# A change to a kernel

A Trainium2 kernel in Tile for eight cores. Each change is traced through the code before it is run; then its result is given, and at the end why.

## The inputs

From the reference program:

~~~python
D_MODEL = 1024
BATCH = 1
SEQ = 512
DEPTH = 1
D_FF = 2816
MLSTM_HEADS = 4
MLSTM_DQK = 128
MLSTM_DV = 256
MLSTM_CHUNK = 64
CONV_WIDTH = 4
FOX_HEADS = 16
FOX_DH = 64
FOX_BLOCK = 128
N_MOD = 9
EPS = 1e-6
MLSTM_QK = MLSTM_HEADS * MLSTM_DQK
MLSTM_V = MLSTM_HEADS * MLSTM_DV
FOX_W = FOX_HEADS * FOX_DH
MIX_SPLITS = (MLSTM_QK, MLSTM_QK, MLSTM_V, MLSTM_V, MLSTM_HEADS, MLSTM_HEADS, FOX_W, FOX_W, FOX_W, FOX_HEADS, D_MODEL, D_MODEL)
MIX_WIDTH = 2 * MLSTM_QK + 2 * MLSTM_V + 2 * MLSTM_HEADS + 3 * FOX_W + FOX_HEADS + 2 * D_MODEL
kernel_name = "hybrid_mlstm_fox_macaron_adaln"
_drawn_inputs = setup_float32
def setup_float32(seed: int = 0) -> dict:
    key = jax.random.key(0)
    ks = jax.random.split(key, 24)
    f32 = jnp.float32
    L = DEPTH
    D = D_MODEL
    def nrm(k, shape, scale):
        return jax.random.normal(k, shape, f32) * scale
    def gain(k, shape):
        return 1.0 + 0.05 * jax.random.normal(k, shape, f32)
    offs = _mix_offsets()
    b_mix = nrm(ks[9], (L, MIX_WIDTH), 0.02)
    b_mix = b_mix.at[:, offs[5]:offs[6]].add(jnp.linspace(3.0, 6.0, MLSTM_HEADS))
    b_mix = b_mix.at[:, offs[9]:offs[10]].add(jnp.linspace(2.0, 7.0, FOX_HEADS))
    return {
        "x": nrm(ks[0], (BATCH, SEQ, D), 1.0),
        "c": nrm(ks[1], (BATCH, D), 1.0),
        "w_ada": nrm(ks[2], (L, D, N_MOD * D), 0.5 * D ** -0.5),
        "b_ada": nrm(ks[3], (L, N_MOD * D), 0.02),
        "ffn1_norm_g": gain(ks[4], (L, D)),
        "ffn1_w_in": nrm(ks[5], (L, D, 2 * D_FF), D ** -0.5),
        "ffn1_w_out": nrm(ks[6], (L, D_FF, D), D_FF ** -0.5),
        "mix_norm_g": gain(ks[7], (L, D)),
        "w_mix": nrm(ks[8], (L, D, MIX_WIDTH), D ** -0.5),
        "b_mix": b_mix,
        "conv_w": nrm(ks[10], (L, CONV_WIDTH, 2 * MLSTM_QK), CONV_WIDTH ** -0.5),
        "conv_b": nrm(ks[11], (L, 2 * MLSTM_QK), 0.02),
        "mlstm_norm_g": gain(ks[12], (L, MLSTM_HEADS, MLSTM_DV)),
        "fox_q_norm_g": gain(ks[13], (L, FOX_HEADS, FOX_DH)),
        "fox_k_norm_g": gain(ks[14], (L, FOX_HEADS, FOX_DH)),
        "w_branch_a": nrm(ks[15], (L, MLSTM_V, D), MLSTM_V ** -0.5),
        "w_branch_b": nrm(ks[16], (L, FOX_W, D), FOX_W ** -0.5),
        "w_out": nrm(ks[17], (L, D, D), D ** -0.5),
        "ffn2_norm_g": gain(ks[18], (L, D)),
        "ffn2_w_in": nrm(ks[19], (L, D, 2 * D_FF), D ** -0.5),
        "ffn2_w_out": nrm(ks[20], (L, D_FF, D), D_FF ** -0.5),
    }
def setup_float32(seed=0):
    import zlib
    import numpy as np
    out = dict(_drawn_inputs(seed))
    spreads = {}
    factors = {'b_ada': 3.69,
     'ffn1_norm_g': 7.629,
     'mix_norm_g': 8.0,
     'conv_b': 64.0,
     'mlstm_norm_g': 44.7,
     'fox_q_norm_g': 8.0,
     'fox_k_norm_g': 8.0,
     'ffn2_norm_g': 7.689,
     'conv_w': 3.448}
    for name, (base, spread) in spreads.items():
        noise = np.random.default_rng([zlib.crc32(name.encode()), seed]).standard_normal(out[name].shape)
        drawn = base * np.exp(spread * noise) if base else spread * noise
        out[name] = __import__('jax').numpy.asarray(drawn.astype(out[name].dtype))
    for name, factor in factors.items():
        out[name] = (out[name] * factor).astype(out[name].dtype)
    return out
def setup_inputs():
    return {k: jnp.asarray(v).astype(jnp.bfloat16) for k, v in setup_float32(0).items()}
~~~

## The kernel

This version passes the check below. Parts that the changes do not touch are left out, as marked.

~~~python
import math
import concourse.bass as bass
from concourse import mybir
from concourse.masks import make_identity
BF = mybir.dt.bfloat16
HF = mybir.dt.float16
F32 = mybir.dt.float32
U32 = mybir.dt.uint32
I32 = mybir.dt.int32
AF = mybir.ActivationFunctionType
OP = mybir.AluOpType
AX = mybir.AxisListType
# ... lines 13 to 17 left out
HT = 256
# ... lines 19 to 25 left out
def kernel(tc, ins, outs):
    nc = tc.nc
    out = outs[0]
    pe, ve, sc, gp, sp = nc.tensor, nc.vector, nc.scalar, nc.gpsimd, nc.sync
    with (
        tc.sbuf_pool(name="wts", bufs=1) as wp,
        tc.sbuf_pool(name="keep", bufs=1) as kp,
        tc.sbuf_pool(name="tmp", bufs=2) as tp,
# ... lines 34 to 43 stand in the diff
            with tc.collective(replica_groups=GROUPS, shared_outs=[dst], sems=1, stream=stream) as cc:
                pat = {"rearrange": "R p S f -> S p R f"} if a2a else pat or {"repeat": "R p f -> S p R f"}
                inc = cc.remote_dma_broadcast_einops(dst, src, remote_sem=cc.sems[0], **pat)
                cc.wait_inc(cc.sems[0], inc, acquire=[dst])
        SYNC = mybir.DependencyInfo(mybir.DependencyClass.Sync, mybir.DependencyReason.DATA)
        big = []
        def bulk(dst, src, after=None):
            ins_ = sp.dma_start(out=dst, in_=src)
            if len(big) >= BULK:
                tc.add_manual_dep(ins_.ins, big[-BULK].ins.name, SYNC, reason="bulk loads in flight")
            if after is not None:
                tc.add_manual_dep(ins_.ins, after.ins.name, SYNC, reason="late loads")
            big.append(ins_)
            return ins_
        ones = kp.tile([128, 256], BF, name="ones")
        ve.memset(ones[:], 1.0)
        pid = sp.partition_id()
        vpid = ve.partition_id()
        vc = kp.tile([8, 128], BF, name="vc")
        v1 = kp.tile([128, 128], BF, name="v1")
        v2 = kp.tile([128, 128], BF, name="v2")
        xt = [kp.tile([128, 1024], BF, name=f"xt{t}") for t in range(4)]
# ... lines 66 to 74 stand in the diff
        def load_ada(name, first, per, after=None):
            t = wp.tile([128, 8, per * 128], BF, name=name, tag=name if per == 2 else "wa")
            src = wada[:, :, bass.ds(pid * (per * 128) + first * 128, per * 128)]
# ... lines 78 to 87 stand in the diff
        def load_w_out(n):
            t = wp.tile([128, 3, 1024], BF, name="wo_" + n)
            for ci, (c0, m) in enumerate(CH):
# ... lines 91 to 99 stand in the diff
            sp.dma_start(out=xo_row[32 * h:32 * h + 32, :], in_=ins["x"][0, bass.ds(pid * 32 + h * HT, 32), :])
        wa2 = load_ada("wa2", 16, 3)
        wmix = ins["w_mix"][0].rearrange("(k p) c -> p k c", p=128)
        bmix = ins["b_mix"]
        wT = wp.tile([128, 8, 4, 128], BF, name="wT")
# ... lines 105 to 119 left out
        sp.dma_start(out=v2[0:4, :], in_=ins["conv_w"][0, :, bass.ds(hid * 128, 128)])
        sp.dma_start(out=v2[4:8, :], in_=ins["conv_w"][0, :, bass.ds(hid * 128 + 512, 128)])
        sp.dma_start(out=cbw[0:1, 0, :], in_=ins["conv_b"][0:1, bass.ds(hid * 128, 128)])
        sp.dma_start(out=cbw[0:1, 1, :], in_=ins["conv_b"][0:1, bass.ds(hid * 128 + 512, 128)])
        for j, c0 in enumerate((col_qm, col_km, col_ga, col_gb)):
            sp.dma_start(out=v2[8 + j:9 + j, :], in_=bmix[0:1, bass.ds(c0, 128)])
        for j, n in enumerate(("fox_q_norm_g", "fox_k_norm_g")):
            sp.dma_start(out=v2[12 + j:13 + j, :],
                         in_=ins[n].rearrange("a h d -> a (h d)")[0:1, bass.ds(pid * 128, 128)])
        for j, c0 in enumerate((col_qm, col_km)):
            for k in range(0, 8, 4):
                bulk(wT[:, k:k + 4, j, :], wmix[:, k:k + 4, bass.ds(c0, 128)])
        for o, c0, n in ((512, col_qf, 128), (640, col_kf, 128), (0, col_v, 256), (256, col_o, 128), (384, col_vf, 128)):
            for k in range(0, 8, 4):
                bulk(wK[:, k:k + 4, o:o + n], wmix[:, k:k + 4, bass.ds(c0, n)])
            sp.dma_start(out=bK[0:1, o:o + n], in_=bmix[0:1, bass.ds(c0, n)])
        gm = kp.tile([128, 128], BF, name="gm")
        sp.dma_start(out=gm[:], in_=ins["mlstm_norm_g"].rearrange("a h d -> a (h d)")[0:1, bass.ds(pid * 128, 128)]
                     .broadcast_to([128, 128]))
        for j, c0 in ((2, col_ga), (3, col_gb)):
            for k in range(0, 8, 4):
                bulk(wT[:, k:k + 4, j, :], wmix[:, k:k + 4, bass.ds(c0, 128)])
        def warm(n):
# ... lines 143 to 151 stand in the diff
        ve.memset(onesf[:], 1.0)
        negf = kp.tile([128, 128], F32, name="negf")
        ve.memset(negf[:], -1.0)
        zerof = kp.tile([128, 256], F32, name="zerof")
        ve.memset(zerof[:], 0.0)
        def rsqrt(v, shape, name):
            p, n = shape
# ... lines 159 to 163 left out
            ve.tensor_scalar(out=y[:p].bitcast(I32), in0=y[:p].bitcast(I32), scalar1=-1.0, scalar2=float(0x5F3759DF),
                             op0=OP.mult, op1=OP.add)
            ve.tensor_tensor(out=t[:p], in0=y[:p], in1=y[:p], op=OP.mult)
            ve.tensor_tensor(out=t[:p], in0=t[:p], in1=v, op=OP.mult)
            ve.scalar_tensor_tensor(out=w[:p], in0=t[:p], scalar=-10.0 / 3, in1=t[:p], op0=OP.add, op1=OP.mult)
# ... lines 169 to 175 stand in the diff
        csil = kp.tile([128, 8], BF, name="csil")
        chalf = kp.tile([128, 8], F32, name="chalf")
# ... lines 178 to 191 stand in the diff
        def ada_mod(every, first, per):
            ve.tensor_tensor(out=mod[:, first:first + 8 * per], in0=every[:].rearrange("p a b -> p (a b)"),
                             in1=v1t[:, first:first + 8 * per], op=OP.add)
        def scale_of(first, row, name):
            t = kp.tile([128, 8], F32, name=name)
            ve.scalar_tensor_tensor(out=t[:], in0=mod[:, first:first + 8], scalar=1.0, in1=v1t[:, row:row + 8],
                                    op0=OP.add, op1=OP.mult)
            return t
        def gate_of(first, mul, name):
# ... lines 201 to 215 stand in the diff
            sq = tp.tile([128, 1024], BF, name="xsq", tag="rcv")
            ve.tensor_tensor_reduce(out=sq[:], in0=xt[2 * h + 1][:], in1=xt[2 * h + 1][:], scale=1.0, scalar=0.0,
                                    op0=OP.mult, op1=OP.add, accum_out=ss[:, 1:2])
            ve.tensor_scalar(out=ss[:], in0=ss[:], scalar1=1.0 / 1024, scalar2=EPS, op0=OP.mult, op1=OP.add)
            rs = rsqrt(ss[:], [128, 2], f"x{h}")
            dgs = []
            for j in range(2):
# ... lines 223 to 247 stand in the diff
                        pe.matmul(ps[:n, j * HT:(j + 1) * HT], lhsT=wi[:, k, j, c0:c0 + n], rhs=rhs(k),
                                  start=(k == 0), stop=(k == 7))
                    if j == 0:
                        continue
                    th = tp.tile([128, HT], F32, name="th", tag="th")
                    sc.activation(out=th[:n], in_=ps[:n, 0:HT], func=AF.Tanh, scale=0.5)
                    ve.scalar_tensor_tensor(out=th[:n], in0=th[:n], scalar=1.0, in1=ps[:n, 0:HT], op0=OP.add,
                                            op1=OP.mult)
                    ve.scalar_tensor_tensor(out=hid_t[:n, ci, :], in0=th[:n], scalar=1.0 / 16, in1=ps[:n, HT:2 * HT],
                                            op0=OP.mult, op1=OP.mult)
            return hid_t
# ... lines 259 to 261 left out
        def scatter(h, terms, name):
            send = tp.tile([128, 8, 8, 32], BF, name="snd_" + name, tag="snd")
            for c2 in range(4):
                ps = mmt()
# ... lines 266 to 271 left out
                if c2 % 2:
                    sc.activation(out=dst, in_=src, func=AF.Copy)
# ... lines 274 to 278 left out
        def add_sum(h, recv, gate, out, name):
            ps = pv.tile([128, HT], F32, name="sum_" + name, tag="av")
            for r in range(8):
                pe.matmul(ps[:], lhsT=ident[:], rhs=recv[:, r, :], start=(r == 0), stop=(r == 7))
            t = tp.tile([128, 8, 32], F32, name="nt", tag="nt")
            ve.tensor_tensor(out=t[:], in0=ps[:].rearrange("p (c i) -> p c i", c=8),
                             in1=gate[:].unsqueeze(2).broadcast_to([128, 8, 32]), op=OP.mult)
            ve.tensor_tensor(out=out, in0=t[:].rearrange("p c i -> p (c i)"), in1=resv[h], op=OP.add)
        def norm_gather(h, A, sh, name, token_major=False):
# ... lines 288 to 294 stand in the diff
            ve.tensor_tensor(out=u[:], in0=res_, in1=A.unsqueeze(2).broadcast_to([128, 8, 32]), op=OP.mult)
            v = tp.tile([128, 32], F32, name="nv", tag="nv")
            ve.tensor_scalar(out=v[:], in0=st[:], scalar1=1.0 / 1024, scalar2=EPS, op0=OP.mult, op1=OP.add)
            rs = rsqrt(v[:], [128, 32], name)
            ve.scalar_tensor_tensor(out=u[:], in0=rs.unsqueeze(1).broadcast_to([128, 8, 32]), scalar=RS, in1=u[:],
                                    op0=OP.mult, op1=OP.mult)
            us = tp.tile([128, HT], HF, name="us", tag="us")
            usv = us[:].rearrange("p (i c) -> p c i", c=8) if token_major else us[:].rearrange("p (c i) -> p c i", c=8)
            ve.tensor_tensor(out=usv, in0=u[:], in1=sh.unsqueeze(2).broadcast_to([128, 8, 32]), op=OP.add)
            ua = kp.tile([128, 8, HT], HF, name="ua_" + name, tag=(f"u13{h}", f"u2{h}")[token_major])
            exchange(ua[:], us[:], f"h{h}")
            if token_major:
# ... lines 307 to 330 stand in the diff
        diag = kp.tile([128, 8, 128], BF, name="diag")
        for j in range(8):
            sc.activation(out=diag[:, j, :], in_=ident[:], func=AF.Copy, scale=v2t[:, j:j + 1])
        hb = kp.tile([128, 2], F32, name="hb")
        ve.tensor_scalar(out=hb[:], in0=v2t[:, 10:12], scalar1=0.5, scalar2=None, op0=OP.mult)
        gq = kp.tile([128, 1], F32, name="gq")
        ve.tensor_scalar(out=gq[:], in0=v2t[:, 12:13], scalar1=0.125, scalar2=None, op0=OP.mult)
        maskq = kp.tile([128, 128], BF, name="maskq")
        gp.memset(maskq[:], 0.0)
        gp.affine_select(out=maskq[:], in_=maskq[:], compare_op=OP.is_ge, fill=NEG, base=0,
                         pattern=[[-1, 128]], channel_multiplier=1)
        maskk = kp.tile([128, 128], BF, name="maskk")
        gp.memset(maskk[:], 0.0)
        gp.affine_select(out=maskk[:], in_=maskk[:], compare_op=OP.is_ge, fill=NEG, base=0,
                         pattern=[[1, 128]], channel_multiplier=-1)
        sel = kp.tile([128, 4], F32, name="sel")
        ve.tensor_tensor(out=sel[:], in0=ident[:, 0:4], in1=ident[:, 64:68], op=OP.add)
        wG = kp.tile([128, 9, 128], BF, name="wG")
        ve.memset(wG[:], 0.0)
        gp.tensor_copy(out=wG[:, 0:8, 32:33], in_=graw[:, 0:8, 1:2])
        gp.tensor_copy(out=wG[:, 0:8, 96:97], in_=graw[:, 0:8, 0:1])
        gp.tensor_copy(out=wG[:, 0:8, 64:68], in_=graw[:, 0:8, 2:3].broadcast_to([128, 8, 4]))
        gp.tensor_copy(out=wG[:, 0:8, 0:4], in_=graw[:, 0:8, 3:4].broadcast_to([128, 8, 4]))
        gp.tensor_copy(out=wG[0:1, 8, 32:33], in_=graw[0:1, 8, 1:2])
        gp.tensor_copy(out=wG[0:1, 8, 96:97], in_=graw[0:1, 8, 0:1])
        gp.tensor_copy(out=wG[0:1, 8, 64:68], in_=graw[0:1, 8, 2:3].broadcast_to([1, 4]))
        gp.tensor_copy(out=wG[0:1, 8, 0:4], in_=graw[0:1, 8, 3:4].broadcast_to([1, 4]))
        zc = [kp.tile([128, 3 + 512], BF, name=f"zc{j}") for j in range(2)]
        qk = [kp.tile([128, 512], BF, name=f"qk{j}") for j in range(2)]
        Q = [kp.tile([128, 512], HF, name=f"Q{j}") for j in range(2)]
        K = [kp.tile([128, 512], HF, name=f"K{j}") for j in range(2)]
        for j in range(2):
            gp.memset(zc[j][:, 0:3], 0.0)
        gp.memset(Q[0][64:68, :], 1.0)
        gp.memset(Q[0][64:65, :], 0.0)
        gp.memset(Q[1][0:64, :], 0.0)
        gp.memset(Q[1][0:4, :], 1.0)
        gp.memset(Q[1][0:1, :], 0.0)
        gp.memset(K[1][0:64, :], 0.0)
        KR = (slice(0, 68), slice(0, 128))
        vm = kp.tile([128, 4, 257], HF, name="vm")
        vf = kp.tile([128, 4, 2, 65], HF, name="vf")
        gp.memset(vm[:, :, 256:257], 1.0)
        gp.memset(vf[:, :, :, 64:65], 1.0)
        so = kp.tile([128, 4, 128], HF, name="so")
        tg = kp.tile([128, 2, 512], HF, name="tg")
        Frow = kp.tile([128, 512], F32, name="Frow")
# ... lines 378 to 393 stand in the diff
            ls = t1.tile([128, HT], F32, name="gls", tag="gls")
            ve.scalar_tensor_tensor(out=ls[:], in0=zi[:], scalar=0.0, in1=na[:], op0=OP.min, op1=OP.subtract)
            ini = 0.0 if h == 0 else Frow[:, HT - 1:HT]
            ve.tensor_tensor_scan(out=Frow[:, hs], data0=ls[:], data1=zerof[:], initial=ini, op0=OP.add, op1=OP.add)
            a = t1.tile([128, HT], F32, name="ga", tag="ga")
            r = slice(32, 33)
            ve.tensor_tensor(out=a[r], in0=zi[96:97], in1=Frow[r, hs], op=OP.subtract)
# ... lines 401 to 403 left out
            hi = t1.tile([128, HT], HF, name="ghi", tag="ghi")
            e = t1.tile([128, HT], HF, name="ge", tag="ge")
            d = t1.tile([128, HT], F32, name="gd", tag="gd")
            ve.tensor_scalar(out=hi[P], in0=Frow[P, hs], scalar1=-1.0, scalar2=None, op0=OP.mult)
            ve.scalar_tensor_tensor(out=d[P], in0=Frow[P, hs], scalar=-1.0, in1=hi[P], op0=OP.mult, op1=OP.subtract)
            ve.tensor_scalar(out=e[P], in0=hi[P], scalar1=sel[P, 1:2], scalar2=sel[P, 0:1], op0=OP.mult, op1=OP.add)
            for j, rr in ((0, slice(64, 68)), (1, slice(0, 4))):
                ve.scalar_tensor_tensor(out=K[j][rr, hs], in0=d[rr], scalar=sel[rr, 2:3], in1=e[rr],
                                        op0=OP.mult, op1=OP.add)
# ... lines 413 to 419 stand in the diff
                pe.matmul(pcol[:, j:j + 1], lhsT=a[r, js], rhs=onesf[r, 0:1], start=True, stop=True)
                pe.matmul(pcol[:, 2 + j:3 + j], lhsT=Frow[r, hj], rhs=onesf[r, 0:1], start=True, stop=False)
                pe.matmul(pcol[:, 2 + j:3 + j], lhsT=Mrow[r, hj], rhs=onesf[r, 0:1], start=False, stop=True)
            ve.tensor_scalar(out=acol[:, 2 * h:2 * h + 2], in0=pcol[:, 0:2], scalar1=math.log(0.25 / math.sqrt(128.0)),
                             scalar2=None, op0=OP.add)
            sc.activation(out=emc[:, 2 * h:2 * h + 2], in_=pcol[:, 2:4], func=AF.Exp, scale=-1.0)
        def project_qk(h):
            u = u2[h]
            ps = mmt()
# ... lines 429 to 432 left out
            for j in range(2):
                sc.activation(out=zc[j][:, 3 + h * HT:3 + (h + 1) * HT], in_=ps[:, j * HT:(j + 1) * HT],
                              func=AF.Identity, bias=v2t[:, 8 + j:9 + j])
        fox = [None, None]
        def project_tok(h, tt):
            u = u2[h]
# ... lines 439 to 442 left out
            p2, p1 = mmt(), mmt()
            first = None
            for ps_, c0, n in ((p2, 512, 256), (p1, 0, 512)):
                for k in range(8):
                    i_ = pe.matmul(ps_[:, 0:n], lhsT=u[:, tt * 128:(tt + 1) * 128, k], rhs=wK[:, k, c0:c0 + n],
                                   start=(k == 0), stop=False)
                    first = first or i_
                pe.matmul(ps_[:, 0:n], lhsT=ones[:, 0:128], rhs=bK[:, c0:c0 + n], start=False, stop=True)
            sq = tp.tile([128, 256], F32, name="fsq", tag="fsq")
            sc.activation(out=sq[:], in_=p2[:, 0:256], func=AF.Square)
            zf = tp.tile([128, 256], F32, name="zf", tag="zf")
            sc.activation(out=zf[:], in_=p2[:, 0:256], func=AF.Copy)
            ve.tensor_reduce(out=ss[:, tt, :], in_=sq[:].rearrange("p (a d) -> p a d", a=4), axis=AX.X, op=OP.add)
            qkn.append(zf)
            to = tp.tile([128, 128], HF, name="to", tag="to")
            sc.activation(out=to[:], in_=p1[:, 256:384], func=AF.Tanh, scale=0.5)
            sc.activation(out=vf[:, T, :, 0:64], in_=p1[:, 384:512].rearrange("p (a d) -> p a d", a=2), func=AF.Copy)
# ... lines 460 to 462 left out
        def project_conv(h):
            hs = slice(h * HT, (h + 1) * HT)
            for j in range(2):
                ps = mmt()
# ... lines 467 to 469 left out
                pe.matmul(ps[:, 0:HT], lhsT=cbw[:, j, :], rhs=ones[:], start=False, stop=True)
                th = tp.tile([128, HT], BF, name="cth2", tag="cth2")
                sc.activation(out=th[:], in_=ps[:, 0:HT], func=AF.Tanh, scale=0.5)
                ve.scalar_tensor_tensor(out=qk[j][:, hs], in0=th[:], scalar=1.0, in1=ps[:, 0:HT], op0=OP.add,
                                        op1=OP.mult)
        def project_gg(h):
            u = u2[h]
            hs = slice(h * HT, (h + 1) * HT)
            ps = mmt()
# ... lines 479 to 482 left out
            for j in range(2):
                sc.activation(out=tg[:, j, hs], in_=ps[:, j * HT:(j + 1) * HT], func=AF.Tanh, scale=0.5,
                              bias=hb[:, j:j + 1])
        def fox_qk(h):
            hs = slice(h * HT, (h + 1) * HT)
            ss, qkn = fox[h]
            v = tp.tile([128, 8], F32, name="fv", tag="fv")
            ve.tensor_scalar(out=v[:], in0=ss[:].rearrange("p a b -> p (a b)"), scalar1=1.0 / 64, scalar2=EPS,
                             op0=OP.mult, op1=OP.add)
            rs = rsqrt(v[:], [128, 8], f"fx{h}")
            pt = pc.tile([128, 2, HT], HF, name="pt", tag="sc")
            for tt in range(2):
                xq = tp.tile([128, 4, 64], HF, name="xq", tag="xq")
                ve.scalar_tensor_tensor(out=xq[:], in0=rs[:, 4 * tt:4 * tt + 4].unsqueeze(2).broadcast_to([128, 4, 64]),
                                        scalar=RS, in1=qkn[tt][:].rearrange("p (a d) -> p a d", a=4),
                                        op0=OP.mult, op1=OP.mult)
                for j in range(2):
                    pe.transpose(pt[:, j, tt * 128:(tt + 1) * 128],
                                 xq[:, 2 * j:2 * j + 2, :].rearrange("p a d -> p (a d)"), identh[:])
            for j, rr in ((0, slice(0, 64)), (1, slice(64, 128))):
                sc.activation(out=K[j][rr, hs], in_=pt[rr, 1, :], func=AF.Copy, scale=v2t[rr, 13:14])
            for j, rr in ((0, slice(0, 64)), (1, slice(64, 128))):
                ve.tensor_scalar(out=Q[j][rr, hs], in0=pt[rr, 0, :], scalar1=gq[rr], scalar2=None, op0=OP.mult)
        mcs, pTs, fTs, ys_ = [None] * 2, [None] * 2, [None] * 2, [None] * 2
        def fox_max(h):
            mc = mcs[h] = tp.tile([128, 4], HF, name="mc", tag="mc")
            for j in range(2):
                for tt in range(2):
                    T = 2 * h + tt
                    n = (T + 1) * 128
                    ps = pc.tile([128, 512], F32, name="s1", tag="sc")
                    pe.matmul(ps[:, 0:n], lhsT=Q[j][KR[j], T * 128:(T + 1) * 128], rhs=K[j][KR[j], 0:n],
                              start=True, stop=False)
                    pe.matmul(ps[:, n - 128:n], lhsT=ident[:], rhs=maskq[:], start=False, stop=True)
                    ve.tensor_reduce(out=mc[:, 2 * j + tt:2 * j + tt + 1], in_=ps[:, 0:n], axis=AX.X, op=OP.max,
                                     negate=True)
        def mlstm_scores(h):
            r = slice(32, 33)
            nb = 2 * h + 2
            bc = mmt("bc")
# ... lines 523 to 525 left out
            pe.matmul(bc[:, 0:128], lhsT=ident[:], rhs=maskk[:], start=False, stop=False)
            pe.matmul(bc[:, 384:512], lhsT=ident[:], rhs=maskk[:], start=False, stop=True)
            pT = pTs[h] = []
            for s in range(nb):
                d = tp.tile([128, HT], BF, name="dm", tag="dm")
                ps = pc.tile([128, 512], F32, name="s2", tag="sc")
# ... lines 532 to 540 left out
                sc.activation(out=dst, in_=src, func=AF.Exp, bias=acol[:, s:s + 1])
                pe.matmul(ps[:, lo:HT], lhsT=qk[1][:, s * 128:(s + 1) * 128], rhs=qk[0][:, h * HT + lo:(h + 1) * HT],
                          start=True, stop=True)
                p = t1.tile([128, HT], BF, name=f"pm{s}", tag=f"pm{s}")
                ve.tensor_tensor(out=p[:, lo:HT], in0=ps[:, lo:HT], in1=d[:, lo:HT], op=OP.mult)
# ... lines 546 to 552 stand in the diff
                ve.tensor_copy(out=Q[j][r0:r0 + 1, hs], in_=pr[r0:r0 + 1, :])
        def mlstm_values(h):
            y = ys_[h] = tp.tile([128, 2, 256], HF, name="y", tag="y")
            av = []
            for tt in range(2):
                ps = pv.tile([128, 512], F32, name="av", tag="av")
# ... lines 559 to 562 left out
                av.append(ps)
            den = tp.tile([128, 2], F32, name="den", tag="den")
            for tt in range(2):
                ve.tensor_copy(out=den[:, tt:tt + 1], in_=av[tt][:, 256:257])
# ... lines 567 to 571 left out
            for tt in range(2):
                sq = tp.tile([128, 256], BF, name="hsq", tag="hsq")
                sc.activation(out=sq[:], in_=av[tt][:, 0:256], func=AF.Square, scale=cc[:, tt:tt + 1],
# ... lines 575 to 578 left out
            for tt in range(2):
                ve.scalar_tensor_tensor(out=y[:, tt, 0:128], in0=av[tt][:, bass.ds(own, 128)], scalar=cc[:, tt:tt + 1],
                                        in1=so[:, 2 * h + tt, :], op0=OP.mult, op1=OP.mult)
        def fox_scores(h):
            fT = fTs[h] = [[], []]
            for j in range(2):
                for s in range(2 * h + 2):
                    lo = 128 if s == 2 * h + 1 else 0
                    ps = pc.tile([128, 512], F32, name="s3", tag="sc")
                    pe.matmul(ps[:, lo:HT], lhsT=K[j][KR[j], s * 128:(s + 1) * 128],
                              rhs=Q[j][KR[j], h * HT + lo:(h + 1) * HT], start=True, stop=(s < 2 * h))
                    if s >= 2 * h:
                        pe.matmul(ps[:, lo:lo + 128], lhsT=ident[:], rhs=maskk[:], start=False, stop=True)
                    p = t1.tile([128, HT], BF, name=f"pf{j}{s}", tag=f"pf{j}{s}")
                    sc.activation(out=p[:, lo:HT], in_=ps[:, lo:HT], func=AF.Exp)
                    fT[j].append(p)
        def fox_values(h):
# ... lines 596 to 602 stand in the diff
                                  start=(s == 0), stop=(s == T))
                rc = tp.tile([128, 2], F32, name="rc", tag="rc")
                ve.reciprocal(out=rc[:], in_=ps[:, :, 64])
                ve.tensor_tensor(out=y[:, tt, 128:256].rearrange("p (a d) -> p a d", a=2), in0=ps[:, :, 0:64],
                                 in1=rc[:].unsqueeze(2).broadcast_to([128, 2, 64]), op=OP.mult)
        def gather_y(h):
            y = ys_[h]
            yt = pc.tile([128, 2, HT], HF, name="yt", tag="sc")
            for j in range(2):
                for tt in range(2):
                    pe.transpose(yt[:, j, tt * 128:(tt + 1) * 128], y[:, tt, j * 128:(j + 1) * 128], identh[:])
            ys = tp.tile([128, 512], HF, name="ys", tag="ys")
            ve.tensor_copy(out=ys[:], in_=yt[:].rearrange("p a b -> p (a b)"))
            ya = kp.tile([128, 8, 512], HF, name=f"ya{h}")
            exchange(ya[:], ys[:], f"h{h}")
            return ya
        def merge(h, ya):
            hs = slice(h * HT, (h + 1) * HT)
            ps = mmt()
            for j in range(2):
                for k in range(8):
                    pe.matmul(ps[:, j * HT:(j + 1) * HT], lhsT=wbr[:, j, k, :], rhs=ya[:, k, j * HT:(j + 1) * HT],
                              start=(k == 0), stop=(k == 7))
            m0 = tp.tile([128, HT], F32, name="m0", tag="m0")
            m1 = tp.tile([128, HT], F32, name="m1", tag="m1")
            mg = tp.tile([128, HT], HF, name="mg", tag="mg")
            ve.scalar_tensor_tensor(out=m0[:], in0=tg[:, 0, hs], scalar=1.0, in1=ps[:, 0:HT], op0=OP.add, op1=OP.mult)
            ve.scalar_tensor_tensor(out=m1[:], in0=tg[:, 1, hs], scalar=1.0, in1=ps[:, HT:512], op0=OP.add, op1=OP.mult)
            ve.tensor_tensor(out=mg[:], in0=m0[:], in1=m1[:], op=OP.add)
            return mg
        def merge_out(h, mg):
            return scatter(h, lambda c: [(wout[:, c * 128:(c + 1) * 128], mg[:])], f"mg{h}")
        def finish(h, recv):
            x3 = tp.tile([128, HT], BF, name="x3", tag="x3")
            add_sum(h, recv, G3, x3[:], f"f2{h}")
            pt = pc.tile([32, 1024], BF, name="ot", tag="sc")
            for c in range(8):
                pe.transpose(pt[:, c * 128:(c + 1) * 128], x3[:, c * 32:(c + 1) * 32], ident[:])
            os_ = tp.tile([32, 1024], BF, name="os", tag="snd")
            ve.tensor_copy(out=os_[:, 0:512], in_=pt[:, 0:512])
            sc.activation(out=os_[:, 512:1024], in_=pt[:, 512:1024], func=AF.Copy)
            oa = dp.tile([HT, 1024], BF, name=f"oa{h}")
# ... lines 645 to 651 stand in the diff
        wbr = wp.tile([128, 2, 8, 128], BF, name="wbr")
        for j, n in enumerate(("w_branch_a", "w_branch_b")):
            src = ins[n][0].rearrange("(k p) c -> p k c", p=128)
            for k in range(0, 8, 4):
                bulk(wbr[:, j, k:k + 4, :], src[:, k:k + 4, bass.ds(pid * 128, 128)])
        wout = wp.tile([128, 1024], BF, name="wout")
# ... lines 658 to 708 stand in the diff
~~~

## The check

Each version is built for the chip and then run in the instruction-level simulator with its race detector on. The run must end, and the outputs must be finite and agree with the reference within bounds. A version can fail by a data race, a semaphore race, a deadlock, NaN or inf, wrong values, a read of memory that it has not written, or a refusal by the build. The simulator fills memory that was never written with NaN and refuses most reads of bytes that still belong to an earlier tile. Tile gives a tile its slot at its first write; tiles of one tag take their slots in the order in which the code first writes them, while other ready work may be reordered; a deadlock over slots is found when the kernel is built.

## Change 1, to the kernel above

~~~diff
--- before.py
+++ after.py
@@ -34,10 +34,21 @@
         tc.sbuf_pool(name="rows", bufs=1) as t1,
         tc.tile_pool(name="dram", bufs=1, space=bass.MemoryType.DRAM) as dp,
         tc.psum_pool(name="pmm", bufs=3) as pm,
-        tc.psum_pool(name="psc", bufs=3) as pc,
+        tc.psum_pool(name="psc", bufs=2) as pc,
         tc.psum_pool(name="pav", bufs=2) as pv,
-        tc.manual_schedule(engines={mybir.EngineType.PE}),
+        tc.psum_pool(name="psm", bufs=3) as pq,
     ):
+        PE_ONLY = {mybir.EngineType.PE}
+        ALL3 = {mybir.EngineType.PE, mybir.EngineType.DVE, mybir.EngineType.Activation}
+        def small(shape, dt, name):
+            t = pq.tile([128, 160], F32, name=name, tag="sm")
+            if dt != F32:
+                t = t[:].bitcast(dt)
+            n = 1
+            for i in shape[1:]:
+                n *= i
+            t = t[0:shape[0], 0:n]
+            return t if len(shape) == 2 else t.rearrange("p (a b) -> p a b", a=shape[1])
         def mmt(name="mm"):
             return pm.tile([128, 512], F32, name=name, tag="mm")
         def exchange(dst, src, stream, a2a=False, pat=None):
@@ -66,9 +77,11 @@
         sc.dma_start(out=vc[:], in_=ins["c"][0].rearrange("(k p) -> k p", p=128))
         for t in range(2):
             sc.dma_start(out=xt[t][:], in_=ins["x"][0, t * 128:(t + 1) * 128, :])
-        sc.dma_start(out=v1[0:72, :], in_=ins["b_ada"][0].rearrange("(k p) -> k p", p=128))
+        ident = kp.tile([128, 128], BF, name="ident")
+        make_identity(nc, ident[:])
+        gp.dma_start(out=v1[0:72, :], in_=ins["b_ada"][0].rearrange("(k p) -> k p", p=128))
         for i, n in enumerate(("ffn1_norm_g", "mix_norm_g", "ffn2_norm_g")):
-            sc.dma_start(out=v1[72 + 8 * i:80 + 8 * i, :], in_=ins[n][0].rearrange("(k p) -> k p", p=128))
+            gp.dma_start(out=v1[72 + 8 * i:80 + 8 * i, :], in_=ins[n][0].rearrange("(k p) -> k p", p=128))
         hid = nc.s_assert_within(pid >> 1, 0, 3, skip_runtime_bounds_check_because="core index is below 8")
         own = nc.s_assert_within((vpid & 1) * 128, 0, 128, skip_runtime_bounds_check_because="0 or 128")
         wada = ins["w_ada"][0].rearrange("(k p) c -> p k c", p=128)
@@ -78,10 +91,12 @@
             for k in range(0, 8, 4):
                 bulk(t[:, k:k + 4, :], src[:, k:k + 4, :], after)
             return t
-        def load_w_in(n):
+        def load_w_in(n, between=()):
             t = wp.tile([128, 8, 2, 352], BF, name="wi_" + n)
             src = ins[n][0].rearrange("(k p) c -> p k c", p=128)
             for j in range(2):
+                for x_ in between if j else ():
+                    bulk(*x_)
                 for k in range(0, 8, 4):
                     bulk(t[:, k:k + 4, j, :], src[:, k:k + 4, bass.ds(pid * 352 + 2816 * j, 352)])
             return t
@@ -91,9 +106,7 @@
                 bulk(t[:m, ci, :], ins[n][0, c0:c0 + m, :])
             return t
         wa1 = load_ada("wa1", 0, 2)
-        wi1 = load_w_in("ffn1_w_in")
-        for t in range(2, 4):
-            sc.dma_start(out=xt[t][:], in_=ins["x"][0, t * 128:(t + 1) * 128, :])
+        wi1 = load_w_in("ffn1_w_in", [(xt[t][:], ins["x"][0, t * 128:(t + 1) * 128, :]) for t in range(2, 4)])
         wo1 = load_w_out("ffn1_w_out")
         xo_row = kp.tile([64, 1024], BF, name="xo_row")
         for h in range(2):
@@ -143,9 +156,9 @@
             ps = pc.tile([128, 512], F32, name="warm", tag="sc")
             for _ in range(n):
                 pe.matmul(ps[:, 0:256], lhsT=ones[:, 0:128], rhs=ones[:], start=True, stop=True)
+        man = tc.manual_schedule(engines=ALL3)
+        man.__enter__()
         warm(14)
-        ident = kp.tile([128, 128], BF, name="ident")
-        make_identity(nc, ident[:])
         identh = kp.tile([128, 128], HF, name="identh")
         ve.tensor_copy(out=identh[:], in_=ident[:])
         onesf = kp.tile([128, 1], F32, name="onesf")
@@ -169,7 +182,7 @@
             ve.scalar_tensor_tensor(out=y[:p], in0=w[:p], scalar=5.0, in1=y[:p], op0=OP.add, op1=OP.mult)
             return y[:p]
         RS = 0.375
-        pst = pv.tile([128, 8], BF, name="pstc", tag="av")
+        pst = small([128, 8], BF, "pstc")
         pe.transpose(pst[:], vc[:], ident[0:8, 0:8])
         cth = kp.tile([128, 8], F32, name="cth")
         sc.activation(out=cth[:], in_=pst[:], func=AF.Tanh, scale=0.5)
@@ -178,14 +191,17 @@
         ve.tensor_scalar(out=chalf[:], in0=pst[:], scalar1=0.5, scalar2=None, op0=OP.mult)
         ve.scalar_tensor_tensor(out=csil[:], in0=cth[:], scalar=1.0, in1=chalf[:], op0=OP.add, op1=OP.mult)
         mod = kp.tile([128, 72], F32, name="mod")
-        def ada_mine(w, per, name):
-            ps = pv.tile([128, 8], F32, name="ps_" + name, tag="av")
+        def ada_mine(w, per, name, eng):
+            ps = small([128, 8], F32, "ps_" + name)
             for b in range(per):
                 for k in range(8):
                     pe.matmul(ps[:, b:b + 1], lhsT=w[:, k, b * 128:(b + 1) * 128], rhs=csil[:, k:k + 1],
                               start=(k == 0), stop=(k == 7))
             mine = kp.tile([128, per], F32, name="mine_" + name)
-            ve.tensor_copy(out=mine[:], in_=ps[:, 0:per])
+            if eng is sc:
+                sc.activation(out=mine[:], in_=ps[:, 0:per], func=AF.Copy)
+            else:
+                ve.tensor_copy(out=mine[:], in_=ps[:, 0:per])
             every = kp.tile([128, 8, per], F32, name="every_" + name)
             exchange(every[:], mine[:], "ada")
             return every
@@ -201,15 +217,8 @@
             t = kp.tile([128, 8], F32, name=name)
             ve.tensor_scalar(out=t[:], in0=mod[:, first:first + 8], scalar1=mul, scalar2=None, op0=OP.mult)
             return t
-        ev1 = ada_mine(wa1, 2, "a1")
-        pst = pv.tile([128, 128], BF, name="pst", tag="av")
-        pe.transpose(pst[:, 0:96], v1[0:96, :], ident[0:96, 0:96])
-        v1t = kp.tile([128, 96], F32, name="v1t")
-        ve.tensor_copy(out=v1t[:], in_=pst[:, 0:96])
-        ada_mod(ev1, 0, 2)
-        A1 = scale_of(8, 72, "A1")
         u1h = [kp.tile([128, 8, HT], HF, name=f"u1{h}", tag=f"u13{h}") for h in range(2)]
-        def x_norm(h):
+        def x_stat(h):
             ss = tp.tile([128, 2], F32, name="ss", tag="ss")
             sq = tp.tile([128, 1024], BF, name="xsq", tag="snd")
             sc.activation(out=sq[:], in_=xt[2 * h][:], func=AF.Square, accum_out=ss[:, 0:1])
@@ -223,25 +232,40 @@
                 dg = tp.tile([128, 128], HF, name="dg", tag=f"dg{j}")
                 ve.tensor_scalar(out=dg[:], in0=identh[:], scalar1=rs[:, j:j + 1], scalar2=RS, op0=OP.mult, op1=OP.mult)
                 dgs.append(dg)
+            return dgs
+        def x_norm(h, dgs):
             for k2 in range(4):
-                ps = (mmt() if k2 < 3 else pc.tile([128, 512], F32, name="xT", tag="sc"))
+                ps = pc.tile([128, 512], F32, name="xT", tag="sc") if k2 % 2 else pv.tile([128, 512], F32, name="xT", tag="av")
                 for i in range(2):
                     k = 2 * k2 + i
                     for j in range(2):
                         pe.matmul(ps[:, i * HT + j * 128:i * HT + (j + 1) * 128],
                                   lhsT=xt[2 * h + j][:, k * 128:(k + 1) * 128], rhs=dgs[j][:], start=True, stop=True)
+                for i in range(2):
+                    k = 2 * k2 + i
                     dst, src = u1h[h][:, k, :], ps[:, i * HT:(i + 1) * HT]
                     if k2 % 2:
                         sc.activation(out=dst, in_=src, func=AF.Identity, scale=A1[:, k:k + 1], bias=mod[:, k:k + 1])
                     else:
                         ve.tensor_scalar(out=dst, in0=src, scalar1=A1[:, k:k + 1], scalar2=mod[:, k:k + 1],
                                          op0=OP.mult, op1=OP.add)
-        warm(8)
-        x_norm(0)
-        def ffn_up(rhs, wi, name):
+        dgA = x_stat(0)
+        ev1 = ada_mine(wa1, 2, "a1", sc)
+        pst = small([128, 128], BF, "pst")
+        pe.transpose(pst[:, 0:96], v1[0:96, :], ident[0:96, 0:96])
+        v1t = kp.tile([128, 96], F32, name="v1t")
+        ve.tensor_copy(out=v1t[:], in_=pst[:, 0:96])
+        warm(10)
+        ada_mod(ev1, 0, 2)
+        A1 = scale_of(8, 72, "A1")
+        x_norm(0, dgA)
+        dgB = x_stat(1)
+        def ffn_up(rhs, wi, name, between=None):
             hid_t = tp.tile([128, 3, HT], HF, name="hid_" + name, tag="hid")
             pss = [mmt() for _ in CH]
             for j in range(2):
+                if j and between:
+                    between()
                 for ci, (c0, n) in enumerate(CH):
                     ps = pss[ci]
                     for k in range(8):
@@ -288,7 +312,7 @@
             res_ = resv[h].rearrange("p (c i) -> p c i", c=8)
             sq = tp.tile([128, HT], BF, name="nsq", tag="nsq")
             sc.activation(out=sq[:], in_=resv[h], func=AF.Square)
-            st = pv.tile([128, 32], F32, name="st_" + name, tag="av")
+            st = small([128, 32], F32, "st_" + name)
             for c in range(8):
                 pe.matmul(st[:], lhsT=ones[:, 0:128], rhs=sq[:, c * 32:(c + 1) * 32], start=(c == 0), stop=(c == 7))
             u = tp.tile([128, 8, 32], F32, name="nu", tag="nu")
@@ -307,24 +331,29 @@
                 return ua[:].rearrange("p r (i c) -> p (r i) c", c=8)
             return ua[:].rearrange("p r (c i) -> p r c i", c=8)
         hidA = ffn_up(lambda k: u1h[0][:, k, :], wi1, "f10")
-        x_norm(1)
+        x_norm(1, dgB)
         rcvA = ffn_down(0, hidA, wo1, "f10")
         res = kp.tile([128, 2, 8, 32], F32, name="res")
         resv = [res[:, h].rearrange("p c i -> p (c i)") for h in range(2)]
-        pst = pv.tile([128, 8, 64], BF, name="pst2", tag="av")
+        pst = pc.tile([128, 8, 64], BF, name="pst2", tag="sc")
         for k in range(8):
             pe.transpose(pst[:, k, :], xo_row[:, k * 128:(k + 1) * 128], ident[0:64, 0:64])
         for h in range(2):
             ve.tensor_copy(out=res[:, h], in_=pst[:, :, 32 * h:32 * h + 32])
         hidB = ffn_up(lambda k: u1h[1][:, k, :], wi1, "f11")
-        ev2 = ada_mine(wa2, 3, "a2")
+        ev2 = ada_mine(wa2, 3, "a2", ve)
         ada_mod(ev2, 16, 3)
         G1 = gate_of(16, 4.0, "G1")
         A2 = scale_of(32, 80, "A2")
         rcvB = ffn_down(1, hidB, wo1, "f11")
         add_sum(0, rcvA, G1, resv[0], "f10")
         u2 = [norm_gather(0, A2[:], mod[:, 24:32], "n20", token_major=True)]
-        pst = pv.tile([128, 128], BF, name="pst3", tag="av")
+        add_sum(1, rcvB, G1, resv[1], "f11")
+        u2.append(norm_gather(1, A2[:], mod[:, 24:32], "n21", token_major=True))
+        man.__exit__(None, None, None)
+        man = tc.manual_schedule(engines=PE_ONLY)
+        man.__enter__()
+        pst = small([128, 128], BF, "pst3")
         pe.transpose(pst[:, 0:14], v2[0:14, :], ident[0:14, 0:14])
         v2t = kp.tile([128, 14], F32, name="v2t")
         ve.tensor_copy(out=v2t[:], in_=pst[:, 0:14])
@@ -378,16 +407,18 @@
         Mrow = kp.tile([128, 512], F32, name="Mrow")
         acol = kp.tile([128, 4], F32, name="acol")
         emc = kp.tile([128, 4], F32, name="emc")
-        def gates(h):
+        def gates_mm(h):
             u = u2[h]
+            z = mmt("gz")
+            for k in range(8):
+                pe.matmul(z[:, 0:HT], lhsT=wG[:, k, :], rhs=u[:, :, k], start=(k == 0), stop=False)
+            pe.matmul(z[:, 0:HT], lhsT=wG[:, 8, :], rhs=ones[:, 0:HT], start=False, stop=True)
+            zi = t1.tile([128, HT], F32, name="gzi", tag="gzi")
+            sc.activation(out=zi[:], in_=z[:, 0:HT], func=AF.Copy)
+            return zi
+        def gates_rows(h, zi):
             hs = slice(h * HT, (h + 1) * HT)
-            z = pv.tile([128, HT], F32, name="gz", tag="av")
-            for k in range(8):
-                pe.matmul(z[:], lhsT=wG[:, k, :], rhs=u[:, :, k], start=(k == 0), stop=False)
-            pe.matmul(z[:], lhsT=wG[:, 8, :], rhs=ones[:, 0:HT], start=False, stop=True)
             na = t1.tile([128, HT], F32, name="gna", tag="gna")
-            zi = t1.tile([128, HT], F32, name="gzi", tag="gzi")
-            sc.activation(out=zi[:], in_=z[:], func=AF.Copy)
             ve.scalar_tensor_tensor(out=na[:], in0=zi[:], scalar=-1.0, in1=zi[:], op0=OP.mult, op1=OP.min)
             sc.activation(out=na[:], in_=na[:], func=AF.Exp)
             sc.activation(out=na[:], in_=na[:], func=AF.Ln, bias=1.0)
@@ -413,7 +444,7 @@
             return a
         def gate_cols(h, a):
             r = slice(32, 33)
-            pcol = pv.tile([128, 4], F32, name="pcol", tag="av")
+            pcol = small([128, 4], F32, "pcol")
             for j in range(2):
                 js = slice(j * 128, (j + 1) * 128)
                 hj = slice(h * HT + j * 128, h * HT + (j + 1) * 128)
@@ -546,7 +577,7 @@
                 pT.append(p)
         def fox_max_rows(h):
             hs = slice(h * HT, (h + 1) * HT)
-            pr = pv.tile([128, HT], HF, name="pr", tag="av")
+            pr = small([128, HT], HF, "pr")
             for j, r0 in ((0, 64), (1, 0)):
                 for tt in range(2):
                     pe.transpose(pr[r0:r0 + 1, tt * 128:(tt + 1) * 128], mcs[h][:, 2 * j + tt:2 * j + tt + 1], identh[:])
@@ -596,7 +627,7 @@
             y = ys_[h]
             for tt in range(2):
                 T = 2 * h + tt
-                ps = pv.tile([128, 2, 65], F32, name="fav", tag="av")
+                ps = small([128, 2, 65], F32, "fav")
                 for j in range(2):
                     for s in range(T + 1):
                         pe.matmul(ps[:, j, :], lhsT=fTs[h][j][s][:, tt * 128:(tt + 1) * 128], rhs=vf[:, s, j, :],
@@ -645,7 +676,8 @@
             exchange(oa[:], os_[:], f"h{h}", pat={"repeat": "R p f -> S (R p) f"})
             sp.dma_start(out=out[0, h * HT:(h + 1) * HT, :], in_=oa[:])
         warm(6)
-        gaA = gates(0)
+        ziA = gates_mm(0)
+        gaA = gates_rows(0, ziA)
         project_qk(0)
         mark = project_tok(0, 0)
         wa3 = load_ada("wa3", 40, 4, after=mark)
@@ -658,51 +690,59 @@
         bulk(wout[:], ins["w_out"][0])
         wi2 = load_w_in("ffn2_w_in")
         wo2 = load_w_out("ffn2_w_out")
-        add_sum(1, rcvB, G1, resv[1], "f11")
-        u2.append(norm_gather(1, A2[:], mod[:, 24:32], "n21", token_major=True))
         project_tok(0, 1)
         gate_cols(0, gaA)
         project_conv(0)
         project_gg(0)
         fox_qk(0)
-        gaB = gates(1)
+        ziB = gates_mm(1)
         mlstm_scores(0)
         project_qk(1)
         fox_max(0)
+        gaB = gates_rows(1, ziB)
         project_tok(1, 0)
         fox_max_rows(0)
         mlstm_values(0)
+        fox_scores(0)
+        project_tok(1, 1)
         gate_cols(1, gaB)
-        project_tok(1, 1)
-        fox_scores(0)
+        fox_values(0)
+        ya0 = gather_y(0)
         project_conv(1)
-        fox_values(0)
+        ev3 = ada_mine(wa3, 4, "a3", ve)
         project_gg(1)
-        ya0 = gather_y(0)
-        ev3 = ada_mine(wa3, 4, "a3")
+        fox_qk(1)
+        mlstm_scores(1)
+        fox_max(1)
+        fox_max_rows(1)
+        mlstm_values(1)
+        fox_scores(1)
+        mgA = merge(0, ya0)
+        fox_values(1)
+        ya1 = gather_y(1)
         ada_mod(ev3, 40, 4)
         G2 = gate_of(40, 0.5, "G2")
         A3 = scale_of(56, 88, "A3")
         G3 = gate_of(64, 4.0, "G3")
-        fox_qk(1)
-        mlstm_scores(1)
-        fox_max(1)
-        mlstm_values(1)
-        fox_max_rows(1)
-        mgA = merge(0, ya0)
-        fox_scores(1)
+        man.__exit__(None, None, None)
+        man = tc.manual_schedule(engines=ALL3)
+        man.__enter__()
         rcvA = merge_out(0, mgA)
-        fox_values(1)
-        ya1 = gather_y(1)
+        warm(8)
         add_sum(0, rcvA, G2, resv[0], "mg0")
         u30 = norm_gather(0, A3[:], mod[:, 48:56], "n30")
         mgB = merge(1, ya1)
         rcvB = merge_out(1, mgB)
-        hidA = ffn_up(lambda k: u30[:, :, k, :], wi2, "f20")
-        add_sum(1, rcvB, G2, resv[1], "mg1")
-        u31 = norm_gather(1, A3[:], mod[:, 48:56], "n31")
+        warm(8)
+        late_norm = []
+        def norm_b():
+            add_sum(1, rcvB, G2, resv[1], "mg1")
+            late_norm.append(norm_gather(1, A3[:], mod[:, 48:56], "n31"))
+        hidA = ffn_up(lambda k: u30[:, :, k, :], wi2, "f20", norm_b)
+        u31 = late_norm[0]
         rcvA = ffn_down(0, hidA, wo2, "f20")
-        hidB = ffn_up(lambda k: u31[:, :, k, :], wi2, "f21")
-        finish(0, rcvA)
+        hidB = ffn_up(lambda k: u31[:, :, k, :], wi2, "f21", lambda: finish(0, rcvA))
         rcvB = ffn_down(1, hidB, wo2, "f21")
+        warm(8)
         finish(1, rcvB)
+        man.__exit__(None, None, None)
~~~

### Trace

1. Hunks, in order.
 - Pools: `psc` goes from 3 to 2, `psm` with 3 buffers is new, and `small()` makes [128,160] F32 tiles of tag `sm`.
 - Constant loads: `ident` moves up, and the `v1` loads move to the `gp` queue.
 - `load_w_in` takes `between`; xt2 and xt3 now load through `bulk`.
 - `manual_schedule` is entered by hand, with ALL3, then PE_ONLY, then ALL3.
 - `pstc`, `ps_*`, `pst`, `st_*`, `pst3`, `pcol`, `pr` and `fav` move to `sm`; `pst2` moves to `sc`; `gz` moves to `mm`.
 - `x_norm` splits into `x_stat` and `x_norm`, and its PSUM moves to `sc` and `av`.
 - `ffn_up` takes a callback between its two j passes.
 - `gates` splits into `gates_mm` and `gates_rows`.
 - The main sequence is reordered, and three `warm(8)` calls are added.

2. PSUM space. Full-bank tiles need 3 (`mm`) + 2 (`sc`) + 2 (`av`) = 7 banks. The `sm` slots are 160*4 = 640 bytes each, so three take 1920 of 2048 bytes. Packed, that makes 8 banks, which is what the skill's PSUM page gives per partition. With each slot padded to a whole bank the sum would be 10 and the build would refuse. The printed lines do not show which rule `psum_pool` applies. The width of 160 with three buffers only makes sense for packing into one bank. This stays a risk.

3. If three slots share a bank, do accumulation groups damage one another? The Trainium skill's PSUM page says that a `first_mm` matmul clears the bits, not the data, over the whole bank in the quadrants it writes. So a group must not be open across a start in another slot.
 - `ada_mine` runs k=0..7 for b=0, then for b=1, each closed before the next.
 - `st` runs c=0..7 without a break.
 - `pcol` runs one single matmul, then a pair, per j.
 - `fav` runs s=0..T for j=0, then for j=1.
 PE follows program order in both schedules, and no `sm` write falls inside another `sm` group. Finished data survives a bit clear. Accumulation is sound.

4. Is there a bank conflict between PE writing one `sm` slot and DVE or ACT reading another? Example: in `fox_values`, tt=1 matmuls may start while DVE reads tt=0's `fav`. On the chip that pair needs ordering. Tile's tracking serializes two engines on one bank within a tensor. Whether the pool's slots count as one tensor is not printed. No printed line drops such an edge, so this remains the second risk.

5. Shapes of `small`.
 - `pr`: the HF view of 160 F32 is 320 wide, and 256 are taken.
 - `pst`: the BF view is 320 wide, and 128 are taken.
 - `fav`: 2*65 = 130 of 160, rearranged with a=2, so `ps[:, :, 64]` is [128,2].
 Transposes write the dtype of their input: BF for `vc`, `v1` and `v2`, HF for `mcs`. Output runs are 8, 96, 14 and 128, all even, so every pair fills an aligned word. The ACT copy of `ps[:, 0:per]` from PSUM to F32 SBUF is legal.

6. First writes of moved names.
 - `ident` is made before `identh`, `pstc` and `pst`.
 - `v1` rows 0:72, 72:80, 80:88 and 88:96 are all loaded, now from `gp`, and the transpose reads 0:96.
 - `v1t` is written before `ada_mod(ev1, 0, 2)`, and `A1` before `x_norm(0, dgA)`.
 - `x_stat(0)` needs xt0 and xt1 from ACT's queue; `x_stat(1)` needs xt2 and xt3, written by `bulk` inside `load_w_in` at j=1.
 All these reads have an earlier writer.

7. Can ALL3 order deadlock over slots? With the engines in program order, it is enough that no tile is used after its tag has wrapped past it.
 - `dg0` and `dg1` have 2 buffers each: dgA and dgB fill them, and nothing else takes them.
 - `xsq` uses `snd` and `rcv` and is finished inside `x_stat`.
 - `x_norm` takes `av`, `sc`, `av`, `sc`: two of each, evacuated within the same call.
 - `warm` takes one `sc` tile, with no reader to wait for.
 None wraps.

8. The callback in `ffn_up`. All three `mm` slots are held across `between()`, so does anything inside ask for a fourth? `norm_b` runs `add_sum` (tag `av`) and `norm_gather` (`st` in `sm`). `finish` uses `av` and one `sc` tile, [32,1024] BF, which is 2048 bytes. No `mm` tile is requested. `rcvB` was sent by `merge_out(1, mgB)` before the callback, and `rcvA` by `ffn_down(0, hidA, wo2, "f20")`. Each core therefore posts its sends before waiting for the matching data, and `late_norm[0]` is filled before it is read. The callback is safe.

9. Receive buffers. The receive allocation line of `scatter` is left out. In the shown order there are at most two live receives: f10 and f11, then mg0 and mg1, then f20, which is first written after mg1 was consumed in `norm_b`. f21 follows `finish(0, rcvA)`. Two buffers of that kind would suffice.

10. `gates` split, with single-buffer `gzi`, `gna` and `ga`. Order: `gates_mm(0)`, `gates_rows(0, ziA)`, `gate_cols(0, gaA)`, `gates_mm(1)`, `gates_rows(1, ziB)`, `gate_cols(1, gaB)`. `ziA` is dead before `ziB` is written, and `gaA` is consumed by `gate_cols(0)` before `gaB`. `initial` reads `Frow[:, HT-1:HT]`, written by half 0. `z` uses 256 of 512 columns of an `mm` bank.

11. PE order in the mixer.
 - Half 0: `fox_max(0)`, `fox_max_rows(0)`, `mlstm_values(0)`, `fox_scores(0)`, `fox_values(0)`, `gather_y(0)`. The Q row comes before the scores and `y` before the gather.
 - Half 1: `project_conv(1)`, `fox_qk(1)`, `mlstm_scores(1)`, `fox_max(1)`, `fox_max_rows(1)`, `mlstm_values(1)`, `fox_scores(1)`, `fox_values(1)`. K rows come from `gates_rows(1)` and `acol` from `gate_cols(1)`, both earlier.
 - The single-buffered `pm{s}` tiles are rewritten after `mlstm_values(0)`, and the `pf` tiles after `fox_values(0)`.
 - Two `zf` buffers: `fox_qk(0)` precedes `project_tok(1, 0)`.

12. `sc` at two slots. `s1`, `s2` and `s3` are each read by DVE or ACT before the next but one; `pt` and `yt` are single tiles. `bc` holds one `mm` slot only within `mlstm_scores`. No cycle arises.

13. Weights and gates. `wa3` shares tag `wa` with `wa2`, whose reader `ada_mine(wa2, 3, "a2", ve)` comes earlier. `G2`, `A3` and `G3` are made after `ada_mod(ev3, 40, 4)` and before `add_sum(0, rcvA, G2, ...)`. `merge(0, ya0)` needs `tg` from `project_gg(0)` and `wbr`, both earlier. Values match the old arithmetic.

14. Weighing. No certain fault appears in data flow, slots or arithmetic. The riskiest new access is the packing of three `sm` slots into the eighth bank: refusal if padded, a bank conflict if the slots are not ordered. `t = pq.tile([128, 160], F32, name=name, tag="sm")` keeps three slots at 1920 bytes, and step 3 closes accumulation. A pass is forecast, with a build refusal as the main alternative.

Verdict before the run: it passes the check (chance of passing: 60 in 100).

### Result

The version was refused by the build.

~~~text
ValueError: Not enough space for pool "psm" with 6 kb per partition, max_allocated=0 in MemoryType.PSUM. There was 1 banks left
Pool allocated at kernel.py:46
~~~

## Trying a fix

Step 2 named this fault: padded slots. The "6 kb" are three `sm` slots of 2 KiB, not 1920 bytes, and pools `pmm`, `psc` and `pav` leave "1 banks". `psm` must take one buffer; `ffn_up` needs all three `mm` slots.

~~~diff
--- before.py
+++ after.py
@@ -37,5 +37,5 @@
         tc.psum_pool(name="psc", bufs=2) as pc,
         tc.psum_pool(name="pav", bufs=2) as pv,
-        tc.psum_pool(name="psm", bufs=3) as pq,
+        tc.psum_pool(name="psm", bufs=1) as pq,
     ):
         PE_ONLY = {mybir.EngineType.PE}
~~~

The pools now take 3 + 2 + 2 + 1 = 8 banks. One `sm` slot brings a deadlock risk, but each printed small tile has its last read in the code before the next one's first write: `pstc`, `ps_*`, `pst`, `st_*`, `pst3`, `pcol`, `pr` and both `fav` tiles. The larger risk is a fault that the refusal hid, in the bitcast views, the ALL3 order or the left-out receive buffers. A pass is likelier than not. Chance of passing: 73 in 100.

The patched version passed the check.

The run confirms that 8 banks fit and that one `sm` slot does not deadlock; the patched version was not run on a chip. The patch cures the fault and gives up the rotation of three small tiles, so each waits for the last use of the one before. "`psm` must take one buffer" holds only while `pmm`, `psc` and `pav` keep theirs: `psc` at 1 and `psm` at 2 also total 8, untried.

## Why change 1 failed

Tile pads every PSUM tile to a whole bank, and the skill's PSUM page gives 8 banks of 2 KiB per partition. Before the change the small tiles took turns in the `av` slots, and the pools used exactly 3 + 3 + 2 = 8 banks. Giving up one `psc` buffer freed a single bank for the new pool.

On a chip. The build refuses this version, so no program exists and nothing reaches a chip.

The trace in hindsight. Step 2 had both sums and then preferred the packed reading because "The width of 160 with three buffers only makes sense for packing into one bank". That took the author's intention as evidence of what the allocator does, and step 14 repeats it.

Steps 3 and 4 ask what happens when `sm` slots share a bank. Under the padding two slots never do, so neither the open-group question nor the second risk arises between slots. In the patched version there is a single `sm` slot, and the `fav` tile of tt=1 waits for the reads of the one before.

Step 8 leaves the `sc` tile in `finish` at 2048 bytes, which is right: 1024 BF elements, one bank.

To carry over. When a change adds a PSUM pool or alters a buffer count, add up the banks as tags times bufs with each tile rounded up to 2 KiB, and compare with 8. A tile narrower than a bank saves no bank under this padding.
